# A change to a kernel

A Trainium2 kernel in raw Bass. Each change is traced through the code before it is run; then its result is given, and at the end why.

## The inputs

From the reference program:

~~~python
D_MODEL = 1024
BATCH = 1
SEQ = 512
DEPTH = 2
HEAD_DIM = 64
N_HEADS = D_MODEL // HEAD_DIM
SB_HEADS = N_HEADS // 2
NSA_HEADS = N_HEADS - SB_HEADS
NSA_KV_GROUPS = 2
FOX_HEADS = N_HEADS
CMP_LEN = 32
CMP_STRIDE = 16
SEL_LEN = 64
SEL_TOP = 16
WINDOW = 512
N_BRANCH = 3
Q_BLOCK = 128
ROPE_THETA = 500000.0
ROT_DIM = HEAD_DIM // 4
D_FF = 256 * ((8 * D_MODEL // 3 + 255) // 256)
CONV_WIDTH = 3
NORM_EPS = 1e-6
N_EVEN = (DEPTH + 1) // 2
N_ODD = DEPTH // 2
SB_W = SB_HEADS * HEAD_DIM
NSA_QW = NSA_HEADS * HEAD_DIM
NSA_KVW = NSA_KV_GROUPS * HEAD_DIM
EVEN_SPLITS = (SB_W, SB_W, SB_W, NSA_QW) + (NSA_KVW,) * 6 + (NSA_HEADS * N_BRANCH,)
EVEN_IN = sum(EVEN_SPLITS)
FOX_W = FOX_HEADS * HEAD_DIM
ODD_SPLITS = (FOX_W, FOX_W, FOX_W, FOX_HEADS)
ODD_IN = sum(ODD_SPLITS)
DEPTH_2 = 1
CTX_LEN = 256
GRID_W = 64
NA_HEADS = 8
NA_WIDTH = NA_HEADS * HEAD_DIM
NA_WIN_ROWS = 8
NA_WIN_COLS = 16
GM_GROUPS = 8
GM_CHUNK = 128
GM_WIDTH = D_MODEL // 2
PEER_HEADS = 8
EPS = 1e-6
def setup_inputs(seed=0):
    out = dict(first_inputs(seed))
    for name, value in second_inputs(seed + 1).items():
        if name != "x":
            out[name + "_2"] = value
    return out
def setup_inputs(seed=0):
    import zlib
    import numpy as np
    out = dict(_drawn_inputs(seed))
    spreads = {}
    factors = {'attn_norm': 2.957,
     'ev_cmp_pos_k': 8.0,
     'ffn_conv_b': 3.838,
     'final_norm': 2.691,
     'ctx_2': 6.579,
     'c_ctx_2': 4.355,
     'ada_b_2': 3.747,
     'norm1_g_2': 8.0,
     'norm2_g_2': 192.842,
     'na_rpb_2': 200.0,
     'gm_ln_g_2': 64.0,
     'gm_bs_2': 34.594,
     'w_proj_a_2': 2.861,
     'final_g_2': 178.181}
    for name, (base, spread) in spreads.items():
        noise = np.random.default_rng([zlib.crc32(name.encode()), seed]).standard_normal(out[name].shape)
        drawn = base * np.exp(spread * noise) if base else spread * noise
        out[name] = jnp.asarray(drawn.astype(out[name].dtype))
    for name, factor in factors.items():
        out[name] = (out[name] * factor).astype(out[name].dtype)
    return out
~~~

## The kernel

This version passes the check below. Parts that the changes do not touch are left out, as marked.

~~~python
import itertools
from contextlib import ExitStack
import numpy as np
import concourse.bass as bass
from concourse import mybir
F32 = mybir.dt.float32
F32R = mybir.dt.float32r
U32 = mybir.dt.uint32
F16 = mybir.dt.float16
ALU = mybir.AluOpType
ACT = mybir.ActivationFunctionType
AX = mybir.AxisListType
P = 128
D = 1024
KT = D // P
T = 512
TT = T // P
DH = 64
FF = 2816
FFT = FF // P
FFH = FFT // 2
# ... lines 22 to 28 left out
N_ADA = 6 * KT
# ... lines 30 to 33 left out
NA_BAND = 256
NA_CTX = NA_EDGE + T + NA_EDGE
CAND = ((0, 0, 2, 16), (32, 2, 4, 8), (48, 4, 8, 4), (64, 8, 16, 1))
# ... lines 37 to 63 left out
    def __init__(self, nc, stack, name, table, step=1):
        self.name, self.step, self.n = name, step, 0
# ... lines 66 to 68 left out
    def next(self, *event):
        self.n += self.step
        if event:
            self.marks[event] = self.n
        return self.sem, self.step
# ... lines 74 to 77 left out
    def at(self, *event):
        return self.sem, self.known[event] if self.known else 1
class Bank:
    def __init__(self, table, signals):
        self.known, self.signals, self.marks = table.get("taken", {}), signals, {}
    def taken(self, u, signal):
        self.marks[u] = (signal.name, signal.n)
    def at(self, u):
        name, n = self.known.get(u, ("act_done", 1))
        return self.signals[name].sem, n
def program(nc, io, table):
    top = ExitStack()
    te, ve, sc, gp, sy = nc.tensor, nc.vector, nc.scalar, nc.gpsimd, nc.sync
    signals = {}
    def signal(name, step=1):
# ... lines 93 to 96 left out
    w_hi_made, w_lo_made, w_used = signal("weights_hi"), signal("weights_lo"), signal("weights_used")
    bank_of = Bank(table, signals)
    def sb(stack, name, shape, dt=F32):
        return stack.enter_context(nc.sbuf_tensor(name, shape, dt))
    bank = [top.enter_context(nc.psum_tensor(f"bank{b}", [P, 512], F32)) for b in range(8)]
    lin = bank[0:2]
    s_bank, t_bank, o_bank, x_bank = bank[2:4], bank[4:6], bank[6], bank[7]
    o_banks = (o_bank, x_bank)
    WMAX = FFH * P
    w_raw = [sb(top, f"w_raw{s}", [P, WMAX if s < 2 else D]) for s in range(4)]
    w_hi = [sb(top, f"w_hi{s}", [P, WMAX], F32R) for s in range(2)]
    w_lo = [sb(top, f"w_lo{s}", [P, WMAX], F32R) for s in range(2)]
    x = sb(top, "x", [P, KT, T])
    h_hi = sb(top, "h_hi", [P, KT, T], F32R)
    h_lo = sb(top, "h_lo", [P, KT, T], F32R)
# ... lines 112 to 114 left out
    mod = sb(top, "mod", [P, N_ADA, 2])
    scaled_g = sb(top, "scaled_g", [P, 3, KT])
    sums = sb(top, "sums", [P, 2 * T])
    acc, nv = sums[:, 0:T], sums[:, T:2 * T]
    ny = sb(top, "norm_y", [P, T])
    hf = [sb(top, f"norm_h{s}", [P, T]) for s in range(2)]
    stat = sb(top, "stat", [P, 32])
# ... lines 122 to 133 left out
    taken_units = [0]
# ... lines 135 to 137 left out
        raw_slot.append(min(free, key=lambda s: seen.get(s, s - 4)))
# ... lines 139 to 151 left out
        U = list(range(a, a + n))
# ... lines 153 to 157 left out
    def split_hi(u):
        if u < n_units:
            s, n = u % 2, width(u)
            sc.wait_ge(*w_in[raw_slot[u]].at(u))
            if u >= 2:
                sc.wait_ge(*w_used.at(u - 2))
            sc.activation(w_hi[s][:, 0:n], w_raw[raw_slot[u]][:, 0:n], ACT.Copy).then_inc(*w_hi_made.next(u))
    def split_lo(u):
        if u < n_units:
            s, n = u % 2, width(u)
            ve.wait_ge(*w_hi_made.at(u))
            ve.tensor_tensor(w_lo[s][:, 0:n], w_raw[raw_slot[u]][:, 0:n], w_hi[s][:, 0:n], ALU.subtract).then_inc(*w_lo_made.next(u))
# ... lines 170 to 174 left out
    def unit(u, groups, ready=None, part=None):
# ... lines 176 to 179 left out
        step = 0
        for low in (False, True):
            if low:
                te.wait_ge(*w_lo_made.at(u))
            for out, blocks in groups:
                for k, (w, hi, lo) in enumerate(blocks):
                    if ready is not None and not low:
                        te.wait_ge(*ready(w))
                    wh, wl = w_hi[s][:, w * P:(w + 1) * P], w_lo[s][:, w * P:(w + 1) * P]
                    for wt, moving in (((wl, hi),) if low else ((wh, hi), (wh, lo))):
                        m = te.matmul(out, wt, moving, start=(not low and k == 0 and moving is hi), stop=(low and k == len(blocks) - 1))
                        step += 1
                        if low and out is groups[-1][0] and k == len(blocks) - 1:
                            m.then_inc(*(pe.next(*part) if part else w_used.next(u)))
                        if step % 3 == 0:
                            yield
    def late_unit(u, out, blocks, ready):
        s, last, step = u % 2, len(blocks) - 1, 0
        te.wait_ge(*w_hi_made.at(u))
        te.wait_ge(*bank_of.at(u - 2))
        for k, low in [(k, low) for low in (False, True) for k in range(last)] + [(last, False), (last, True)]:
            w, hi, lo = blocks[k]
            if low and k == 0:
                te.wait_ge(*w_lo_made.at(u))
            if not low:
                te.wait_ge(*ready(w))
            for moving in (hi,) if low else (hi, lo):
                m = te.matmul(out, (w_lo if low else w_hi)[s][:, w * P:(w + 1) * P], moving, start=(step == 0), stop=(step == 3 * last + 2))
                step += 1
                if step == 3 * len(blocks):
                    m.then_inc(*w_used.next(u))
                if step % 3 == 0:
                    yield
    def run(steps, n=1 << 30):
        for _ in range(n):
            if next(steps, "ended") == "ended":
                break
    h_blocks = [(k, h_hi[:, k, :], h_lo[:, k, :]) for k in range(KT)]
    def h_unit(u, ready=None):
        return unit(u, [(lin[u % 2][:, :], h_blocks)], ready)
    def ended(name):
        for s in (pe, dve, act, pool, w_used, w_lo_made):
            s.mark("end", name)
    def after(engine, name):
        for s in (pe, dve, act, pool, w_used, w_lo_made):
            sem, n = s.at("end", name)
            if n:
                engine.wait_ge(sem, n)
# ... lines 228 to 231 left out
    def inputs(name, gain):
# ... lines 233 to 250 left out
        ended("inputs")
    def parts_scalar(name, k, gain):
        sc.activation(h_hi[:, k, :], x[:, k, :], ACT.Identity, scale=gain(k)).then_inc(*act.next("h hi", name, k))
    def parts_vector(name, k, gain):
        ve.wait_ge(*act.at("h hi", name, k))
        ve.scalar_tensor_tensor(h_lo[:, k, :], x[:, k, :], gain(k), h_hi[:, k, :], ALU.mult, ALU.subtract).then_inc(*dve.next("h", name, k))
    def square_scalar(name, k):
        if k >= 2:
            sc.wait_ge(*pool.at("squares", name, k - 2))
        sc.activation(hf[k % 2][:, :], x[:, k, :], ACT.Square).then_inc(*act.next("square", name, k))
    def add_squares_pool(name):
        gp.memset(acc[:, :], 0.0).then_inc(*pool.next())
        for k in range(KT):
            gp.wait_ge(*act.at("square", name, k))
            gp.wait_ge(*pool.here())
            gp.tensor_tensor(acc[:, :], acc[:, :], hf[k % 2][:, :], ALU.add).then_inc(*pool.next("squares", name, k))
    def sums_tensor(name, squares):
        te.wait_ge(*pool.at("ones"))
        te.wait_ge(*pool.at("squares", squares, KT - 1))
        for j in range(TT):
            m = te.matmul(t_bank[0][:, j:j + 1], acc[:, j * P:(j + 1) * P], ones[:, 0:1], start=True, stop=True)
        m.then_inc(*pe.next(name, "sum"))
    def spread_tensor(name, diag, out, n=TT):
        te.wait_ge(*dve.at(name, "diag"))
        for j in range(n):
            m = te.matmul(out[:, j * P:(j + 1) * P], ones[:, :], diag[:, j * P:(j + 1) * P], start=True, stop=True)
        m.then_inc(*pe.next(name, "spread"))
    def root_scalar(name, y, t):
        sc.wait_ge(*dve.at(name, "recip"))
        sc.activation(y, t, ACT.Sqrt).then_inc(*act.next(name, "root"))
    def rstd_scalar(name):
        sc.preload_act_table_set("sqrt_and_others")
        root_scalar(name, stat[:, 8:12], stat[:, 4:8])
        sc.wait_ge(*pe.at(name, "spread"))
        sc.activation(ny[:, :], t_bank[1][:, :], ACT.Copy).then_inc(*act.next(name, "rstd"))
# ... lines 286 to 300 left out
    def rstd_vector(name):
        ve.wait_ge(*pe.at(name, "sum"))
        ve.tensor_scalar(stat[:, 0:4], t_bank[0][:, 0:4], 1.0 / D, EPS, ALU.mult, ALU.add).then_inc(*dve.next())
        inverse_root(name, stat[:, 0:4], stat[:, 4:8], stat[:, 8:12])
        diagonal(hf[0], stat[:, 8:12]).then_inc(*dve.next(name, "diag"))
    def first_two(name, squares, ua, ub):
        a, b = (h_unit(u, lambda k: dve.at("h", name, k)) for u in (ua, ub))
# ... lines 308 to 311 left out
        sums_tensor(name, squares)
        run(b, 2)
        spread_tensor(name, hf[0], t_bank[1])
        run(b)
    def first_units(name, squares, ua, ub):
        steps = h_unit(ua, lambda k: dve.at("h", name, k))
        run(steps, 6)
        sums_tensor(name, squares)
        run(steps)
        steps = h_unit(ub)
        run(steps, 5)
        spread_tensor(name, hf[0], t_bank[1])
        run(steps)
    def scaled(dst, lin_part, n=P):
        return ve.tensor_tensor(dst, lin_part, ny[0:n, :], ALU.mult)
    def shifted_scalar(name, k, hi, n, shift):
        sc.wait_ge(*dve.at(name, "scaled", k))
        sc.activation(hi[:, k, :], hf[k % 2][:, 0:n], ACT.Identity, bias=shift(k)).then_inc(*act.next(name, "hi", k))
    def shifted_vector(name, src, rows, hi, lo, n, gain, shift):
        for k in range(KT + 1):
            if k < KT:
                if k >= 2:
                    ve.wait_ge(*dve.at("h", name, k - 2))
                ve.scalar_tensor_tensor(hf[k % 2][:, 0:n], src[:, k, :], gain(k), rows, ALU.mult, ALU.mult).then_inc(*dve.next(name, "scaled", k))
# ... lines 336 to 364 stand in the diff
            sums_tensor(name, squares)
            spread_tensor(name, hf[0], t_bank[1])
        def scalar():
            after(sc, before)
            sc.preload_act_table_set("sqrt_and_others")
            root_scalar(name, stat[:, 8:12], stat[:, 4:8])
            for k in range(1, KT, 2):
                sc.wait_ge(*dve.at(name, "x", k))
                sc.dma_start(io["out"][:, k - 1:k + 1, :], x[:, k - 1:k + 1, :]).then_inc(*store.next("out", k))
            sc.wait_ge(*store.at("out", KT - 1))
        def vector():
            after(ve, before)
            rstd_vector(name)
            ve.wait_ge(*pe.at(name, "spread"))
            for k in range(KT):
                ve.scalar_tensor_tensor(x[:, k, :], x[:, k, :], gain(k), t_bank[1][:, :], ALU.mult, ALU.mult).then_inc(*dve.next(name, "x", k))
# ... lines 381 to 383 left out
        ended(name)
    def context_norm(ctx_name, cx, hc_hi, hc_lo):
        rows_c, total = s_bank[0][:, 0:CTX], t_bank[0][:, 16:16 + CTT]
        v, t, y = (twin[:, j * 12 + 4:j * 12 + 4 + CTT] for j in range(3))
        diag_c = hf[1]
        def tensor(n):
            if n == 0:
                te.wait_ge(*pool.at("ctx squares", KT - 1))
                for j in range(CTT):
                    m = te.matmul(total[:, j:j + 1], acc_c[:, j * P:(j + 1) * P], ones[:, 0:1], start=True, stop=True)
                m.then_inc(*pe.next(ctx_name, "sum"))
            if n == 2:
                te.wait_ge(*dve.at(ctx_name, "diag"))
                for j in range(CTT):
                    m = te.matmul(rows_c[:, j * P:(j + 1) * P], ones[:, :], diag_c[:, j * P:(j + 1) * P], start=True, stop=True)
                m.then_inc(*pe.next(ctx_name, "spread"))
        def scalar(n):
            if n == 1:
                sc.preload_act_table_set("sqrt_and_others")
                root_scalar(ctx_name, y, t)
            if n >= 4:
                for k in (2 * n - 8, 2 * n - 7):
                    shifted_scalar(ctx_name, k, hc_hi, CTX, lambda k: mod[:, k, 1:2])
        def vector(n):
            if n == 1:
                ve.wait_ge(*pe.at(ctx_name, "sum"))
                ve.tensor_scalar(v, total, 1.0 / D, EPS, ALU.mult, ALU.add).then_inc(*dve.next())
                inverse_root(ctx_name, v, t, y)
                diagonal(diag_c, y, CTT).then_inc(*dve.next(ctx_name, "diag"))
            if n >= 4:
                if n == 4:
                    ve.wait_ge(*pe.at(ctx_name, "spread"))
                for k in (2 * n - 8, 2 * n - 7):
                    if k >= 2:
                        ve.wait_ge(*dve.at("h", ctx_name, k - 2))
                    ve.scalar_tensor_tensor(hf[k % 2][:, 0:CTX], cx[:, k, :], scaled_g[:, 1, k:k + 1], rows_c, ALU.mult, ALU.mult).then_inc(*dve.next(ctx_name, "scaled", k))
                for k in (2 * n - 8, 2 * n - 7):
                    ve.wait_ge(*act.at(ctx_name, "hi", k))
                    ve.scalar_tensor_tensor(hc_lo[:, k, :], hf[k % 2][:, 0:CTX], mod[:, k, 1:2], hc_hi[:, k, :], ALU.add, ALU.subtract).then_inc(*dve.next("h", ctx_name, k))
        return tensor, scalar, vector
    def twin_norm(name, ctx_name, before, squares, U, hc_blocks):
        gain, shift = (lambda k: both_g[:, k:k + 1]), (lambda k: mod[:, k, 0:1])
        both_g = stat[:, 24:32]
        uq, uk, uv = U
        v, t, y = (st_n[:, j * 12:j * 12 + 12] for j, st_n in ((0, twin), (1, twin), (2, twin)))
        def tensor():
# ... lines 430 to 432 left out
            te.wait_ge(*pool.at("squares", squares, KT - 1))
            te.wait_ge(*pool.at("twin squares", KT - 1))
            for j in range(TT):
                te.matmul(t_bank[0][:, j:j + 1], acc[:, j * P:(j + 1) * P], ones[:, 0:1], start=True, stop=True)
            for j in range(TT):
                m = te.matmul(t_bank[0][:, TT + CTT + j:TT + CTT + j + 1], nv[:, j * P:(j + 1) * P], ones[:, 0:1], start=True, stop=True)
            m.then_inc(*pe.next(name, "sum"))
            run(unit(uv, [(o_bank[:, 0:CTX], hc_blocks)], None, ("na ctx sum", 2)))
            spread_tensor(name, hf[0], t_bank[1])
            te.wait_ge(*dve.at("final", "diag"))
            for j in range(TT):
                m = te.matmul(s_bank[1][:, j * P:(j + 1) * P], ones[:, :], acc[:, j * P:(j + 1) * P], start=True, stop=True)
            m.then_inc(*pe.next("final", "spread"))
        def scalar():
            split_hi(uv)
            after(sc, before)
            sc.preload_act_table_set("sqrt_and_others")
            root_scalar("final", y[:, 0:4], t[:, 0:4])
            root_scalar(name, y[:, 6:10], t[:, 6:10])
            sc.wait_ge(*pe.at("final", "spread"))
            sc.activation(ny[:, :], s_bank[1][:, :], ACT.Copy).then_inc(*act.next("final", "rstd"))
            for k in range(KT):
                shifted_scalar(name, k, h_hi, T, shift)
        def vector():
            after(ve, before)
            ve.tensor_tensor(both_g, col("final_norm", 0, KT), scaled_g[:, 0, :], ALU.mult).then_inc(*dve.next())
            split_lo(uv)
            ve.wait_ge(*pe.at(name, "sum"))
            ve.tensor_scalar(v[:, 0:4], t_bank[0][:, 0:4], 1.0 / D, EPS, ALU.mult, ALU.add).then_inc(*dve.next())
# ... lines 462 to 464 left out
            ve.scalar_tensor_tensor(v[:, 6:10], t_bank[0][:, 6:10], 1.0 / D, v[:, 6:10], ALU.mult, ALU.mult).then_inc(*dve.next())
# ... lines 466 to 470 left out
            diagonal(hf[0], y[:, 6:10]).then_inc(*dve.next(name, "diag"))
            diagonal(acc, y[:, 0:4]).then_inc(*dve.next("final", "diag"))
            ve.wait_ge(*pe.at(name, "spread"))
# ... lines 474 to 478 left out
    def final_x_pool(name):
        gp.wait_ge(*act.at("final", "rstd"))
        for k in range(KT):
            gp.wait_ge(*dve.at(name, "scaled", k))
            gp.tensor_scalar(x[:, k, :], x[:, k, :], col("final_norm", k), None, ALU.mult).then_inc(*pool.next())
            gp.wait_ge(*pool.here())
            gp.tensor_tensor(x[:, k, :], x[:, k, :], ny[:, :], ALU.mult).then_inc(*pool.next("final x", k))
    def out_scalar(name, U, then=None, gain=None, ahead=0):
# ... lines 487 to 494 left out
    def out_vector(name, U, then=None, gain=None, by=None, beside=None, ahead=0):
        for n, u in enumerate(U):
# ... lines 497 to 500 left out
            ve.wait_ge(*w_used.at(u))
            if by is None:
                ve.tensor_tensor(x[:, n, :], lin[u % 2][:, :], x[:, n, :], ALU.add).then_inc(*dve.next(name, "x", n))
            else:
                ve.scalar_tensor_tensor(x[:, n, :], lin[u % 2][:, :], by(n), x[:, n, :], ALU.mult, ALU.add).then_inc(*dve.next(name, "x", n))
# ... lines 506 to 511 left out
    def out_proj(name, before, hi, lo, ready, order, then, gain=None, by=None, U=None, begun=()):
        U = U or take(KT)
        blocks = [(k, hi[:, k, :], lo[:, k, :]) for k in order]
        def tensor():
            for n, u in enumerate(U):
                if n < len(begun):
                    run(begun[n])
                else:
                    run(unit(u, [(lin[u % 2][:, :], blocks)], ready if n == 0 else None))
        def scalar():
            out_scalar(name, U, then, gain, len(begun))
        def vector():
            out_vector(name, U, then, gain, by, ahead=len(begun))
        def gpsimd():
            after(gp, before)
            add_squares_pool(then)
        tensor()
        scalar()
        vector()
        gpsimd()
        ended(name)
# ... lines 533 to 538 left out
    def row_max(S, mx, nm, scale, guard=False):
# ... lines 540 to 554 left out
    def nsa(norm_name, st, o_hi, o_lo):
        names = ("gates", "k_cmp", "v_cmp", "k_sel", "k_win", "v_sel", "v_win")
        U, UQ = dict(zip(names, take(7))), take(4)
# ... lines 558 to 565 left out
        keys = [sb(st, f"k_branch{b}", [P, T]) for b in range(2)]
        vals = [sb(st, f"v_branch{b}", [P, TT, P]) for b in range(2)]
        raw = sb(st, "nsa_raw", [P, T])
# ... lines 569 to 575 left out
        first = ExitStack()
# ... lines 577 to 715 left out
        def tensor():
            query = None
            for g in range(slots + 3):
# ... lines 719 to 724 left out
                if g % 12 == 1 and p < 3:
                    query = h_unit(UQ[p + 1])
                for hh in range(2):
                    rows = head_rows(hh)
                    if g < slots:
# ... lines 730 to 733 left out
                        key = (kc, keys[0], keys[1])[b]
# ... lines 735 to 864 left out
    def pair_vector(U, buffers, s, name, p, gain=None, flip=False):
# ... lines 866 to 917 left out
                ve.scalar_tensor_tensor(scaled_g[:, s, :], mod[:, chunk * KT:(chunk + 1) * KT, c], 1.0, col(gain, 0, KT), ALU.add, ALU.mult).then_inc(*dve.next("scaled_g"))
            yield
        return tiles_gpsimd, rows_scalar, silu_scalar, products_vector
    def ffn(layer, norm_name, before, st, then, gain=None, context=None):
# ... lines 922 to 930 left out
        def tensor():
            for half, (U, V) in enumerate(halves):
                if half == 0:
                    first_units(norm_name, norm_name, U[0], U[1])
                for u in U[2 if half == 0 else 0:]:
                    run(h_unit(u))
                for n, u in enumerate(V):
                    ready = (lambda k: dve.at(name, "g", half, k)) if n == 0 else None
                    run(unit(u, [(lin[u % 2][:, :], g_blocks)], ready))
                    if half == 0 and context:
                        context[0](n)
        def scalar():
            for half, (U, V) in enumerate(halves):
                for f in range(FFH):
# ... lines 945 to 955 left out
                    bias = col("conv_b", layer * FFT + half * FFH + f)
# ... lines 957 to 1035 left out
                gp.tensor_tensor(acc[:, :], acc[:, :], hf[0][:, :], ALU.add).then_inc(*pool.next("squares", then, k))
# ... lines 1037 to 1045 left out
    def stacked_buffers(st, name, qf=None, kf=None, vT=None):
# ... lines 1047 to 1095 left out
    def stacked_vector(U, B, name, p, gain=None, flip=False):
# ... lines 1097 to 1130 left out
        U = [take(3) for _ in range(4)]
# ... lines 1132 to 1290 left out
        U = [take(3) for _ in range(8)]
# ... lines 1292 to 1482 left out
    def neighbour(norm_name, before, st, y_hi, y_lo, U, hc_blocks):
# ... lines 1484 to 1489 left out
        bias = [sb(st, f"na_bias{s}", [P, 2, NA_BAND]) for s in range(2)]
# ... lines 1491 to 1503 left out
        def first_tensor():
            uq, uk, uv = U[0]
            ready = lambda k: dve.at("h", norm_name, k)
# ... lines 1507 to 1718 left out
    def gating(before, V, st, y_hi, y_lo):
        U = take(CT)
# ... lines 1721 to 1763 left out
        def scalar():
# ... lines 1765 to 1768 left out
            for k, u in enumerate(V):
                if k > 1:
                    split_hi(u + 1)
                if k < 2:
                    sc.wait_ge(*dve.at("gv raw", k))
                    sc.activation(gv[:, k, :], hf[k][:, :], ACT.Gelu_apprx_tanh).then_inc(*act.next("gv", k))
                else:
                    sc.wait_ge(*w_used.at(u))
                    sc.activation(gv[:, k, :], lin[u % 2][:, :], ACT.Gelu_apprx_tanh).then_inc(*act.next("gv", k))
                    bank_of.taken(u, act)
            def gelu_u(k):
                u = U[k]
                split_hi(u + 1)
                sc.wait_ge(*w_used.at(u))
# ... lines 1783 to 1787 left out
            for k in range(CT):
# ... lines 1789 to 1791 left out
                sc.activation(hf[k % 2][:, :], gv[:, k, :], ACT.Square).then_inc(*act.next("gm", "square", k))
            sc.wait_ge(*w_used.at(U[2]))
# ... lines 1794 to 1799 left out
            sc.wait_ge(*w_used.at(U[3]))
# ... lines 1801 to 1803 left out
            for n in range(TT):
                sc.wait_ge(*pe.at("gv turned", n))
                sc.activation(vn[:, n, :], t_bank[n % 2][:, :], ACT.Copy).then_inc(*act.next("vn", n))
# ... lines 1807 to 1809 left out
            for k in range(CT):
                sc.wait_ge(*dve.at("gm mixed", k))
                sc.activation(y_hi[:, k, :], mix[k % 2][:, :], ACT.Copy).then_inc(*act.next("gm hi", k))
            gate_scalar("gb", 0, merge_b, hf[1])
        def vector():
# ... lines 1815 to 1821 left out
            for k in range(CT):
                ve.tensor_tensor(gv[:, k, :], gv[:, k, :], mean[:, :], ALU.subtract).then_inc(*dve.next("gm centred", k))
# ... lines 1824 to 1828 left out
            for k in range(CT):
                ve.scalar_tensor_tensor(gv[:, k, :], gv[:, k, :], col("ln_g", k), ny[:, :], ALU.mult, ALU.mult).then_inc(*dve.next())
# ... lines 1831 to 1834 left out
            for k in range(CT):
                t = mix[k % 2]
                ve.wait_ge(*pe.at("mixed", k))
                ve.tensor_tensor(t[:, :].rearrange("p (n q) -> p n q", n=TT), s_bank[k % 2][:, :].rearrange("p (n q) -> p n q", n=TT),
# ... lines 1839 to 1841 left out
                ve.wait_ge(*act.at("gm hi", k))
                ve.tensor_tensor(y_lo[:, k, :], t[:, :], y_hi[:, k, :], ALU.subtract).then_inc(*dve.next("gm", k))
# ... lines 1844 to 1846 left out
        ended("gating")
    def merge(before, st, a_hi, a_lo, b_hi, b_lo, m_hi, m_lo):
        U = [take(3) for _ in range(KT)]
        ga, gb = hf
# ... lines 1851 to 1853 left out
        def tensor():
            for n, (ua, ub, uc) in enumerate(U):
                if n:
                    run(h_unit(ua))
                    run(h_unit(ub))
                    te.wait_ge(*dve.at("merge b", n - 1))
                run(unit(uc, [(lin[uc % 2][:, :], [(k, a_hi[:, k, :], a_lo[:, k, :]) for k in range(CT)]),
                              (x_bank[:, :], [(CT + k, b_hi[:, k, :], b_lo[:, k, :]) for k in range(CT)])], None if n else made))
        def scalar():
            for n, (ua, ub, uc) in enumerate(U):
                if n:
                    split_hi(ua + 1)
                    gate_scalar("ga", n, ua, ga)
                    split_hi(ub + 1)
                    gate_scalar("gb", n, ub, gb)
                split_hi(uc + 1)
                if n == 0:
                    after(sc, before)
                sc.wait_ge(*dve.at("merged", n))
                sc.activation(m_hi[:, n, :], mm[:, :], ACT.Copy).then_inc(*act.next("m hi", n))
        def vector():
            after(ve, before)
            for n, (ua, ub, uc) in enumerate(U):
                for u in (ua, ub, uc)[0 if n else 1:]:
                    split_lo(u + 1)
                ve.wait_ge(*w_used.at(uc))
                ve.wait_ge(*act.at("gb", n))
                ve.tensor_tensor(ga[:, :], lin[uc % 2][:, :], ga[:, :], ALU.mult).then_inc(*dve.next("merge a", n))
                bank_of.taken(uc, dve)
                ve.tensor_tensor(gb[:, :], x_bank[:, :], gb[:, :], ALU.mult).then_inc(*dve.next("merge b", n))
                ve.wait_ge(*dve.here())
                ve.tensor_tensor(mm[:, :], ga[:, :], gb[:, :], ALU.add).then_inc(*dve.next("merged", n))
                ve.wait_ge(*act.at("m hi", n))
                ve.tensor_tensor(m_lo[:, n, :], mm[:, :], m_hi[:, n, :], ALU.subtract).then_inc(*dve.next("m", n))
# ... lines 1888 to 1890 left out
        ended("merge")
# ... lines 1892 to 1895 left out
    dense = slice(P, T)
    hd_blocks = [(k, h_hi[:, k, dense], h_lo[:, k, dense]) for k in range(KT)]
    def hd_unit(u):
        return unit(u, [(lin[u % 2][:, 0:TD], hd_blocks)])
    def ahead_scalar(U, stage, first):
        for n, u in enumerate(U, first):
# ... lines 1902 to 1904 left out
            sc.wait_ge(*w_used.at(u))
            if n >= 2:
                sc.wait_ge(*u_out[b].at(n - 2))
            sc.activation(stage[b][:, :], lin[u % 2][:, 0:TD], ACT.Copy).then_inc(*act.next("ahead", n))
            bank_of.taken(u, act)
            sc.wait_ge(*act.here())
            sc.dma_start(u_dram[n], stage[b][:, :]).then_inc(*u_out[b].next(n))
            yield
    def top16(rows):
        for vals, index, src, work in rows:
            ve.max(vals[0], src).then_inc(*dve.next())
        ve.wait_ge(*dve.here())
        for vals, index, src, work in rows:
            ve.max_index(index[0], vals[0], src).then_inc(*dve.next())
            ve.match_replace(work, vals[0], src, -3e38).then_inc(*dve.next())
        ve.wait_ge(*dve.here())
        for vals, index, src, work in rows:
            ve.max(vals[1], work).then_inc(*dve.next())
# ... lines 1923 to 1972 stand in the diff
                    for n0 in range(0, TT, 2):
                        ve.wait_ge(*dve.here())
                        top16([((vals[:, n, j - 1, 0:8], vals[:, n, j - 1, 8:16]), (index[:, n, j - 1, 0:8], index[:, n, j - 1, 8:16]),
                                ps[(j - 1) % 2][:, n, :], work[n % 2][:, 0:P]) for n in (n0, n0 + 1)])
                    dve.mark("key tops", j - 1)
        def gpsimd():
            after(gp, before)
            gp.wait_ge(*w_lo_made.at(U[1]))
            for u in U[1:]:
                split_lo_pool(u + 1)
        tensor()
        scalar()
        vector()
        gpsimd()
        ended("keys")
    iota_in = loaded("iota_in")
    def combine(before, st, vals, index, work, stage, iota, gT, iT, jT, less_g, less_i, own_h, own_g, own_e, first_rows):
        U = take(40)
# ... lines 1991 to 2000 left out
        step = [sb(st, f"idx_step{half}", [P, K16, H8], F16) for half in range(2)]
# ... lines 2002 to 2008 left out
        def turn_res(i):
# ... lines 2010 to 2012 left out
            for n in range(3):
                m = te.transpose(t_bank[0][:, n * P:(n + 1) * P], res[i % 2][:, n, :], ident[:, :])
            m.then_inc(*pe.next("slots", i))
        def tensor():
            for n, u in enumerate(U):
                run(hd_unit(u))
                if n == 4:
                    after(te, before)
                    te.wait_ge(*dve.at("whole h"))
                    for k in range(KT):
                        m = te.transpose(o_banks[k // 4][:, k % 4 * P:(k % 4 + 1) * P], whole_h[:, k, :], ident[:, :])
                    m.then_inc(*pe.next("whole h"))
                if n == 24:
                    turn_res(1)
                if n == 36:
                    turn_res(2)
            turn_res(3)
        def take_res(i):
            sc.wait_ge(*pe.at("slots", i))
            for n, dst, scale in ((0, gT, 1.0), (1, iT, 1.0), (2, jT, 1.0), (0, less_g, -1.0), (1, less_i, -1.0)):
                sc.activation(dst[:, (i - 1) * P:i * P], t_bank[0][:, n * P:(n + 1) * P], ACT.Copy, scale=scale).then_inc(*act.next("slots", i))
        def scalar():
# ... lines 2035 to 2039 left out
            sc.preload_act_table_set("exp_and_others")
            run(more, 2)
            sc.wait_ge(*slot16_in.at("in"))
            for half in range(2):
                sc.activation(places[half][:, :, :], slot16[:, half * K16:(half + 1) * K16].unsqueeze(2).to_broadcast([P, K16, HK]),
                              ACT.Copy).then_inc(*act.next("places", half))
# ... lines 2046 to 2050 left out
            for half in range(2):
                sc.activation(own_h[:, half * KT // 2:(half + 1) * KT // 2, :], o_banks[half][:, :].rearrange("p (k c) -> p k c", c=P), ACT.Copy).then_inc(*act.next("own h"))
# ... lines 2053 to 2064 left out
        def vector():
            after(ve, before)
            ve.tensor_tensor(whole_h[:, :, :], h_hi[:, :, 0:P], h_lo[:, :, 0:P], ALU.add).then_inc(*dve.next("whole h"))
            def finish(i):
# ... lines 2069 to 2071 left out
                ve.tensor_reduce(rs[:, :], g3, AX.X, ALU.add).then_inc(*dve.next())
# ... lines 2073 to 2084 left out
            for i in range(TT):
# ... lines 2086 to 2088 left out
                for at, lo, hi, n in CAND:
                    ve.tensor_tensor(cand[:, :, at:at + (hi - lo) * n].rearrange("p h (a b) -> p h a b", b=n),
                                     v4[:, :, 0, lo:hi].unsqueeze(3).to_broadcast([P, H8, hi - lo, n]),
                                     v4[:, :, 1, 0:n].unsqueeze(2).to_broadcast([P, H8, hi - lo, n]), ALU.add).then_inc(*dve.next())
# ... lines 2093 to 2102 left out
                ve.tensor_copy(step[1][:, :, :].rearrange("p a h -> p h a"), i4[:, :, 1, :]).then_inc(*dve.next())
                ve.wait_ge(*dve.here())
                for n, (at, by) in enumerate(((32, -8.0), (48, -4.0), (64, -3.0))):
                    ve.tensor_scalar(past[n][:, :], posf[:, :], float(at), by, ALU.is_ge, ALU.mult).then_inc(*dve.next())
# ... lines 2107 to 2109 left out
                ve.tensor_tensor(steps[:, :, 1:K16], idxf[:, :, 1:K16], idxf[:, :, 0:K16 - 1], ALU.subtract).then_inc(*dve.next())
# ... lines 2111 to 2151 left out
    def scatter(before, st, stage, iota, gT, iT, jT, less_g, less_i):
        U = take(16)
        HOLD = 5
        A = [sb(st, f"oneA{b}", [P, 4, P]) for b in range(HOLD)]
# ... lines 2156 to 2160 left out
        def tensor():
            after(te, before)
            for s in range(groups):
                if s % 6 == 0:
                    more = hd_unit(U[s // 6])
                te.wait_ge(*dve.at("one A", s))
                te.wait_ge(*act.at("last one A", s))
                te.wait_ge(*(pool if s % 2 else dve).at("one B", s))
                if s >= 4:
                    te.wait_ge(*act.at("G", s - 4))
                for n in range(4):
                    m = te.matmul(banks[s % 4][:, n * P:(n + 1) * P], B[s % HOLD][:, n, :], A[s % HOLD][:, n, :], start=True, stop=True)
                m.then_inc(*pe.next("G", s))
                run(more, (2, 1, 1, 2, 1, 2)[s % 6])
        def scalar():
# ... lines 2176 to 2178 left out
            def last_one(s):
                if s < groups:
# ... lines 2181 to 2187 left out
                    sc.activation(A[s % HOLD][:, 3, :], away[s % 2][:, :], ACT.Relu, scale=less_g[:, t:t + 1],
                                  bias=gT[:, t:t + 1]).then_inc(*act.next("last one A", s))
# ... lines 2190 to 2257 left out
    def experts(before, st, ring, own_h, own_g, own_e):
# ... lines 2259 to 2265 left out
        e_parts = [[sb(st, f"e_{n}{b}", [P, KT, TD], F32R) for n in ("hi", "lo")] for b in range(2)]
# ... lines 2267 to 2302 left out
        def tensor():
            after(te, before)
            for n, (g, U, V) in enumerate(whole):
                for u in U:
                    run(hd_unit(u))
                out_units(V, g, *e_parts[0])
                if n in FILLS:
                    out_units(ahead[FILLS[n]], FILLS[n], *e_parts[1])
# ... lines 2311 to 2367 left out
        def scalar():
# ... lines 2369 to 2375 left out
            for i, (g, U, V) in enumerate(whole):
# ... lines 2377 to 2385 left out
                for n, u in enumerate(V):
# ... lines 2387 to 2391 left out
                    if i == len(whole) - 1:
# ... lines 2393 to 2395 left out
                        sc.activation(hf[n % 2][:, :], x[:, n, :], ACT.Square).then_inc(*act.next("square", "peer", n))
# ... lines 2397 to 2401 left out
        def add_out(n, u, g):
            ve.wait_ge(*w_used.at(u))
            ve.scalar_tensor_tensor(x[:, n, dense], lin[u % 2][:, 0:TD], mod[:, 5 * KT + n, 0:1], x[:, n, dense], ALU.mult, ALU.add).then_inc(*dve.next("peer", "x", g, n))
# ... lines 2405 to 2490 left out
        ended("peer")
    acc_c = sb(top, "acc_c", [P, CTX])
    twin = sb(top, "twin_stat", [P, 36])
    def ctx_squares(cx, cx_in):
        gp.memset(acc_c[:, :], 0.0).then_inc(*pool.next())
        gp.wait_ge(*cx_in.at("in"))
        for k in range(KT):
# ... lines 2498 to 2501 left out
            gp.tensor_tensor(acc_c[:, :], acc_c[:, :], s, ALU.add).then_inc(*pool.next("ctx squares", k))
# ... lines 2503 to 2505 left out
    with ExitStack() as st:
# ... lines 2507 to 2513 left out
        out_proj("ev_out", "stick", o_hi, o_lo, *even_blocks, "ffn_norm0", ffn_gain[0], U=V, begun=begun)
    with ExitStack() as st:
        ffn(0, "ffn_norm0", "ev_out", st, "attn1", attn_gain[1])
    with ExitStack() as st:
# ... lines 2518 to 2521 left out
        out_proj("od_out", "fox", o_hi, o_lo, lambda k: dve.at("fx out", k), range(KT), "ffn_norm1", ffn_gain[1], U=V, begun=begun)
    with ExitStack() as st:
# ... lines 2524 to 2527 left out
        gp.wait_ge(*act.at("ffn_norm1", "rstd"))
        ctx_squares(cx, cx_in)
        hc_hi = sb(st, "hc_hi", [P, KT, CTX], F32R)
        hc_lo = sb(st, "hc_lo", [P, KT, CTX], F32R)
        hc_blocks = [(k, hc_hi[:, k, :], hc_lo[:, k, :]) for k in range(KT)]
        with ExitStack() as s2:
            ffn(1, "ffn_norm1", "od_out", s2, "final", context=context_norm("ctx", cx, hc_hi, hc_lo))
        ya = [sb(st, f"ya{p}", [P, CT, T], F32R) for p in range(2)]
        with ExitStack() as s2:
            UN = [take(3) for _ in range(4)]
            UN[0] = [UN[0][2], UN[0][0], UN[0][1]]
            twin_norm("norm1", "ctx", "ffn1", "final", UN[0], hc_blocks)
            V = neighbour("norm1", "ctx", s2, *ya, UN, hc_blocks)
        yb = [sb(st, f"yb{p}", [P, CT, T], F32R) for p in range(2)]
        with ExitStack() as s2:
            gating("neighbour", V, s2, *yb)
        with ExitStack() as s2:
# ... lines 2545 to 2552 stand in the diff
        s1 = ExitStack()
        stage = [sb(s1, f"u_stage{b}", [P, TD]) for b in range(2)]
        slots = [sb(s1, "iota", [P, P])] + [sb(s1, n, [P, TD]) for n in ("gT", "iT", "jT", "less_g", "less_i")]
        with ExitStack() as s2:
# ... lines 2557 to 2563 stand in the diff
        s1.close()
        experts("scatter", st, ring, *own)
    y_out = signal("y_out", 16)
    norm_out("final_g", "peer", "peer", lambda k: col("final_g", k), y_out)
    assert taken_units[0] == n_units
    found = {name: s.marks for name, s in signals.items()}
    found["taken"] = bank_of.marks
    top.close()
    return found
def units_of(w, blocks=KT):
    k, n = w.shape
    return w.reshape(blocks, P, n // P, P).transpose(2, 1, 0, 3).reshape(n // P, P, blocks * P)
def padded(w, n=P):
    out = np.zeros((w.shape[0], n), w.dtype)
    out[:, :w.shape[1]] = w
    return out
def by_tile(v):
    return v.reshape(-1, P).T
def tables():
# ... lines 2583 to 2607 left out
    for first in (0, 16, DH - 16):
        c, other = (first + own_col)[:, None], (first - 8 + off)[None, :]
# ... lines 2610 to 2618 left out
    first = [at + (a - lo) * n for at, lo, hi, n in CAND for a in range(lo, hi)]
    put("slot16", np.broadcast_to(np.array(first + list(range(16)), np.float32), (P, 32)))
# ... lines 2621 to 2655 left out
    U = a["peer_u_2"][0].reshape(PEER_GROUPS, 8, P, KT, P).transpose(0, 1, 4, 3, 2).reshape(PEER_GROUPS, 8, P, D)
# ... lines 2657 to 2669 left out
    for name, key in (("attn_norm", "attn_norm"), ("ffn_norm", "ffn_norm"), ("final_norm", "final_norm"), ("norm1", "norm1_g_2"),
                      ("norm2", "norm2_g_2"), ("final_g", "final_g_2"), ("conv_w", "ffn_conv_w"), ("conv_b", "ffn_conv_b"),
                      ("ada_b", "ada_b_2"), ("ln_g", "gm_ln_g_2")):
# ... lines 2673 to 2677 left out
    for name, key in (("pe_k", "ev_cmp_pos_k"), ("pe_v", "ev_cmp_pos_v")):
# ... lines 2679 to 2681 left out
    for n, key in enumerate(("ev_cmp_w_k", "ev_cmp_w_v")):
# ... lines 2683 to 2712 left out
~~~

## The check

Each version is built for the chip and then run in the instruction-level simulator with its race detector on. The run must end, and the outputs must be finite and agree with the reference within bounds. A version can fail by a data race, a semaphore race, a deadlock, NaN or inf, wrong values, a read of memory that it has not written, or a refusal by the build. The simulator fills memory that was never written with NaN and refuses most reads of bytes that still belong to an earlier tile. The race detector takes semaphore waits and drains, with what follows from them, as order. Queue order serves between TensorE's matmuls and transposes, except in the row-tile case below; on another engine it does not order a compute instruction's write after an earlier compute instruction's read, whatever the distance. It also counts as data races, when nothing orders them, two engines on one PSUM bank and 32-partition quadrant, reads included; two matmuls from different row tiles of one tiling mode into one bank and quadrant; and two Pool instructions in which different Q7 cores both read or both write the same 16 partitions, the cores being counted from each operand's start partition. A wait on an engine's compute instruction covers its earlier compute instructions. Most reads of SBUF or PSUM bytes last written under another tensor's name are refused, padding included.

## Change 1, to the kernel above

~~~diff
--- before.py
+++ after.py
@@ -336,29 +336,6 @@
             if k:
                 ve.wait_ge(*act.at(name, "hi", k - 1))
                 ve.scalar_tensor_tensor(lo[:, k - 1, :], hf[(k - 1) % 2][:, 0:n], shift(k - 1), hi[:, k - 1, :], ALU.add, ALU.subtract).then_inc(*dve.next("h", name, k - 1))
-    def norm(name, before, squares, gain, shift):
-        nxt = taken_units[0]
-        def tensor():
-            after(te, before)
-            sums_tensor(name, squares)
-            spread_tensor(name, hf[0], t_bank[1])
-        def scalar():
-            split_hi(nxt + 1)
-            after(sc, before)
-            sc.preload_act_table_set("sqrt_and_others")
-            root_scalar(name, stat[:, 8:12], stat[:, 4:8])
-            for k in range(KT):
-                shifted_scalar(name, k, h_hi, T, shift)
-        def vector():
-            after(ve, before)
-            split_lo(nxt + 1)
-            rstd_vector(name)
-            ve.wait_ge(*pe.at(name, "spread"))
-            shifted_vector(name, x, t_bank[1][:, :], h_hi, h_lo, T, gain, shift)
-        tensor()
-        scalar()
-        vector()
-        ended(name)
     def norm_out(name, before, squares, gain, store):
         def tensor():
             after(te, before)
@@ -1923,50 +1900,118 @@
         ve.wait_ge(*dve.here())
         for vals, index, src, work in rows:
             ve.max_index(index[1], vals[1], work).then_inc(*dve.next())
-    def keys(before, st, vals, index, work):
+    def block_unit(u, ready, used=None):
+        s = u % 2
+        te.wait_ge(*w_hi_made.at(u))
+        te.wait_ge(*w_lo_made.at(u))
+        te.wait_ge(*bank_of.at(u - 2))
+        for k in range(KT):
+            te.wait_ge(*ready(k))
+            wt = slice(k * P, (k + 1) * P)
+            te.matmul(lin[s][:, :], w_hi[s][:, wt], h_hi[:, k, :], start=(k == 0), stop=False)
+            te.matmul(lin[s][:, :], w_hi[s][:, wt], h_lo[:, k, :], start=False, stop=False)
+            m = te.matmul(lin[s][:, :], w_lo[s][:, wt], h_hi[:, k, :], start=False, stop=(k == KT - 1))
+            if used:
+                m.then_inc(*pe.next(used, k))
+            yield
+    def keys(before, raw, st, vals, index, work):
+        name, gain, shift = "keys norm", (lambda k: scaled_g[:, 2, k:k + 1]), (lambda k: mod[:, 3 * KT + k, 0:1])
         U = take(16)
         keysT = sb(st, "keysT", [P, 16, P])
         qT = [sb(st, f"pq{j}", [P, T]) for j in range(2)]
         ps = [sb(st, f"ps{j}", [P, TT, P]) for j in range(2)]
         keys_in = loaded("keys_in")
+        shift_parts = sb(st, "shift_parts", [P, KT, 2], F32R)
+        shift_sum, shift_col = t_bank[0][:, 8:12], stat[:, 16:18]
+        def shift_tensor(n, u):
+            te.wait_ge(*dve.at("shift parts"))
+            step = 0
+            for k in range(KT):
+                for w in (w_hi, w_lo):
+                    m = te.matmul(shift_sum[:, 2 * n:2 * n + 2], w[u % 2][:, k * P:(k + 1) * P], shift_parts[:, k, :], start=(step == 0), stop=(step == 2 * KT - 1))
+                    step += 1
+            m.then_inc(*w_used.next(u))
         def tensor():
-            firsts = [h_unit(u, lambda k: dve.at("h", before, k)) for u in U[:2]]
+            first, second = (block_unit(u, lambda k: dve.at("h", raw, k), used) for u, used in ((U[0], None), (U[1], "raw used")))
+            run(first, 5)
+            after(te, before)
+            sums_tensor(name, raw)
+            run(first)
+            shift_tensor(0, U[0])
+            run(second, 2)
+            spread_tensor(name, hf[0], t_bank[1])
+            run(second)
+            shift_tensor(1, U[1])
+            shared = [h_unit(u, lambda k: dve.at("h", name, k)) for u in U[2:4]]
             for _ in range(5):
-                run(firsts[0], 1)
-                run(firsts[1], 1)
-            for j in range(17):
+                run(shared[0], 1)
+                run(shared[1], 1)
+            for j in range(2, 17):
                 if j < 16:
-                    run(firsts[j] if j < 2 else h_unit(U[j]))
-                if j:
-                    b = (j - 1) % 2
-                    te.wait_ge(*act.at("query", j - 1))
+                    run(shared[j - 2] if j < 4 else h_unit(U[j]))
+                for i in (0, 1) if j == 2 else (j - 1,):
+                    te.wait_ge(*act.at("query", i))
                     te.wait_ge(*keys_in.at("in"))
-                    if j >= 3:
-                        te.wait_ge(*act.at("key scores", j - 3))
+                    if i >= 2:
+                        te.wait_ge(*act.at("key scores", i - 2))
                     for n in range(TT):
-                        m = te.matmul(t_bank[b][:, n * P:(n + 1) * P], qT[b][:, n * P:(n + 1) * P], keysT[:, j - 1, :], start=True, stop=True)
-                    m.then_inc(*pe.next("key scores", j - 1))
+                        m = te.matmul(t_bank[i % 2][:, n * P:(n + 1) * P], qT[i % 2][:, n * P:(n + 1) * P], keysT[:, i, :], start=True, stop=True)
+                    m.then_inc(*pe.next("key scores", i))
         def scalar():
+            split_hi(U[1])
             after(sc, before)
             sc.dma_start(keysT[:, :, :], io["keys"]).then_inc(*keys_in.next("in"))
-            for j in range(17):
+            sc.activation(shift_parts[:, :, 0], mod[:, 3 * KT:4 * KT, 0], ACT.Copy).then_inc(*act.next("shift hi"))
+            sc.preload_act_table_set("sqrt_and_others")
+            root_scalar(name, stat[:, 8:12], stat[:, 4:8])
+            split_hi(U[2])
+            sc.wait_ge(*pe.at(name, "spread"))
+            sc.activation(ny[:, :], t_bank[1][:, :], ACT.Copy).then_inc(*act.next(name, "rstd"))
+            for k in range(KT):
+                sc.wait_ge(*pe.at("raw used", k))
+                shifted_scalar(name, k, h_hi, T, shift)
+                if k == 4:
+                    split_hi(U[3])
+            for j in range(2):
+                sc.wait_ge(*dve.at("query shift"))
+                sc.activation(qT[j][:, :], qT[j][:, :], ACT.Identity, bias=shift_col[:, j:j + 1]).then_inc(*act.next("query", j))
+            for j in range(2, 17):
                 if j < 16:
                     u = U[j]
-                    if j:
+                    if j >= 3:
                         split_hi(u + 1)
                     sc.wait_ge(*w_used.at(u))
-                    if j >= 2:
-                        sc.wait_ge(*pe.at("key scores", j - 2))
+                    sc.wait_ge(*pe.at("key scores", j - 2))
                     sc.activation(qT[j % 2][:, :], lin[u % 2][:, :], ACT.Copy).then_inc(*act.next("query", j))
                     bank_of.taken(u, act)
-                if j:
-                    b = (j - 1) % 2
-                    sc.wait_ge(*pe.at("key scores", j - 1))
-                    if j >= 3:
-                        sc.wait_ge(*dve.at("key tops", j - 3))
-                    sc.activation(ps[b][:, :, :], t_bank[b][:, :].rearrange("p (n k) -> p n k", n=TT), ACT.Copy).then_inc(*act.next("key scores", j - 1))
+                for i in (0, 1) if j == 2 else (j - 1,):
+                    sc.wait_ge(*pe.at("key scores", i))
+                    if i >= 2:
+                        sc.wait_ge(*dve.at("key tops", i - 2))
+                    sc.activation(ps[i % 2][:, :, :], t_bank[i % 2][:, :].rearrange("p (n k) -> p n k", n=TT), ACT.Copy).then_inc(*act.next("key scores", i))
+        def query_vector(j):
+            ve.wait_ge(*w_used.at(U[j]))
+            ve.tensor_tensor(qT[j][:, :], lin[U[j] % 2][:, :], ny[:, :], ALU.mult).then_inc(*dve.next("raw query", j))
+            bank_of.taken(U[j], dve)
         def vector():
             after(ve, before)
+            ve.wait_ge(*act.at("shift hi"))
+            ve.tensor_tensor(shift_parts[:, :, 1], mod[:, 3 * KT:4 * KT, 0], shift_parts[:, :, 0], ALU.subtract).then_inc(*dve.next("shift parts"))
+            split_lo(U[1])
+            rstd_vector(name)
+            ve.wait_ge(*act.at(name, "rstd"))
+            query_vector(0)
+            for k in range(KT + 1):
+                if k == 3:
+                    query_vector(1)
+                    ve.tensor_reduce(shift_col, shift_sum.rearrange("p (j q) -> p j q", q=2), AX.X, ALU.add).then_inc(*dve.next("query shift"))
+                if k < KT:
+                    if k >= 2:
+                        ve.wait_ge(*dve.at("h", name, k - 2))
+                    ve.scalar_tensor_tensor(hf[k % 2][:, :], x[:, k, :], gain(k), ny[:, :], ALU.mult, ALU.mult).then_inc(*dve.next(name, "scaled", k))
+                if k:
+                    ve.wait_ge(*act.at(name, "hi", k - 1))
+                    ve.scalar_tensor_tensor(h_lo[:, k - 1, :], hf[(k - 1) % 2][:, :], shift(k - 1), h_hi[:, k - 1, :], ALU.add, ALU.subtract).then_inc(*dve.next("h", name, k - 1))
             for j in range(17):
                 if j:
                     ve.wait_ge(*act.at("key scores", j - 1))
@@ -2545,8 +2590,8 @@
             m_hi = sb(s2, "m_hi", [P, KT, T], F32R)
             m_lo = sb(s2, "m_lo", [P, KT, T], F32R)
             merge("gating", s2, *ya, *yb, m_hi, m_lo)
-            out_proj("out2", "merge", m_hi, m_lo, lambda k: dve.at("m", k), range(KT), "norm2", by=lambda n: mod[:, 2 * KT + n, 0:1])
-    norm("norm2", "out2", "norm2", lambda k: scaled_g[:, 2, k:k + 1], lambda k: mod[:, 3 * KT + k, 0:1])
+            out_proj("out2", "merge", m_hi, m_lo, lambda k: dve.at("m", k), range(KT), "norm2",
+                     lambda k: scaled_g[:, 2, k:k + 1], by=lambda n: mod[:, 2 * KT + n, 0:1])
     with ExitStack() as st:
         ring = [sb(st, f"own_row{r}", [P, D]) for r in range(RING)]
         own = sb(st, "own_h", [P, KT, P]), sb(st, "own_g", [P, HK]), sb(st, "own_e", [P, HK], U32)
@@ -2557,7 +2602,7 @@
             tops = sb(s2, "pvals", [P, TT, 16, K16]), sb(s2, "pindex", [P, TT, 16, K16], U32)
             work = [sb(s2, f"pwork{j}", [P, 256]) for j in range(2)]
             with ExitStack() as s3:
-                keys("norm2", s3, *tops, work)
+                keys("out2", "norm2", s3, *tops, work)
             combine("keys", s2, *tops, work, stage, *slots, *own, lambda: first_rows(ring, own[2]))
         with ExitStack() as s2:
             scatter("combine", s2, stage, *slots)
~~~

### Trace

1. Hunks in order.
   - `norm` is deleted, and with it the separate norm2 phase: its sums, spread, shift and `split_hi/split_lo(nxt + 1)`.
   - `block_unit` is new: three matmuls per k into `lin[s]`, with an optional `pe` event per k.
   - `keys` takes `raw`. It adds `shift_parts` [P, 8, 2] F32R, `shift_sum` = `t_bank[0][:, 8:12]` and `shift_col` = `stat[:, 16:18]`. Its first two units run on raw parts in `h_hi/h_lo`, while the norm's statistics run in `t_bank[0]`, `t_bank[1]`, `hf` and `ny`.
   - `out_proj("out2", ...)` is given a gain, so it writes raw parts under event "norm2".
   - The call becomes `keys("out2", "norm2", ...)`.

2. Algebra. The raw parts are x·gain. Query j < 2 is `lin * ny` plus W^T·shift, since h = x·gain·rstd + shift and rstd varies by token, which is the column. `ny` holds the spread rstd on all partitions. The four products W_hi·s_hi, W_hi·s_lo, W_lo·s_hi and W_lo·s_lo land in two columns, and `tensor_reduce` over q=2 adds them. This is arithmetically right.

3. Weight slots: does dropping `norm` lose the splits for U[1]? `split_hi(U[1])` opens `scalar` and waits on `w_used(U[1]-2)`, the last out_proj unit. `split_lo(U[1])` is in `vector`. `split_hi(U[2])` waits on `w_used(U[0])`, which `shift_tensor(0, U[0])` raises by `m.then_inc(*w_used.next(u))`. `split_hi(U[3])`, at k=4, waits on `w_used(U[1])` from `shift_tensor(1)`. From j=3 on, `split_hi(u + 1)` prepares U[4] onward. On the Pool side, the printed loop begins with `split_lo_pool(U[2])`. Every unit has its split.

4. Is there a cycle? `shift_tensor(0)` needs "shift parts", which needs "shift hi" from ScalarE, issued before `root_scalar`. `root_scalar` needs "recip", which needs the sum, and the sum is issued before the shift. `query_vector(0)` needs `w_used(U[0])`. `spread_tensor` needs "diag", which VectorE makes before `query_vector(0)`. ScalarE's `split_hi(U[2])` needs only the shift. The scaled loop at k=3 needs `w_used(U[1])`, which needs the second unit on raw parts only. ScalarE at k=0 waits for `raw used` 0, which is raised without any normed part. No cycle appears on the printed lines.

5. Overwriting raw parts. ScalarE writes `h_hi[:, k, :]` after `pe.at("raw used", k)`, raised on the last of unit U[1]'s three matmuls for k. Unit U[0] precedes it on the same queue. VectorE writes `h_lo[:, k-1, :]` after `act.at(name, "hi", k - 1)`, so it inherits that wait. The old readers are covered.

6. PSUM bank `t_bank[0]`. The tensor queue issues
   - `run(first, 5)`, then `after(te, before)`;
   - `sums_tensor(name, raw)`, four matmuls into `t_bank[0][:, 0:4]`, raising (name, "sum");
   - `run(first)`, k = 5, 6, 7, nine matmuls into `lin`;
   - `shift_tensor(0, U[0])`, 16 matmuls into `t_bank[0][:, 8:10]`, all 128 partitions.

   The VectorE queue issues the `shift_parts` subtraction, `split_lo(U[1])`, then `rstd_vector`: `ve.wait_ge(*pe.at(name, "sum"))` and `ve.tensor_scalar(stat[:, 0:4], t_bank[0][:, 0:4], ...)`. Both touch one bank and the same four quadrants. The question is whether anything orders the VectorE read before the PE write.

7. The waits on the tensor queue between the sum and the shift matmuls are, for k = 5, 6, 7, `te.wait_ge(*ready(k))`, that is `dve.at("h", raw, k)`, raised in out_proj. In `shift_tensor` the only wait is `te.wait_ge(*dve.at("shift parts"))`. That event takes its `dve` count in `vector` before `split_lo(U[1])` and before `rstd_vector`, so the statistics read has a higher count and the wait does not reach it. `block_unit` for U[0] waited on its own weights and on `bank_of.at(U[0] - 2)`, all earlier. The first wait that covers the VectorE read is `dve.at(name, "diag")` in `spread_tensor`, and that stands after `run(second, 2)`, after `shift_tensor(0)`.

8. The other direction: could the read come ordered after the shift matmuls? VectorE waits on (name, "sum"), which is raised before them, and on nothing from `shift_tensor(0)` until `query_vector(0)` waits on `w_used(U[0])`, after the read. So neither order is enforced. Disjoint columns do not help: the Trainium skill's PSUM page says a TensorE write and a VectorE read in one bank and quadrant collide even at disjoint columns, and that the chip does not arbitrate. Nine matmuls of 512 columns lie between, but that is time, not order.

9. Remaining places. `shift_tensor(1)` follows "diag" on the tensor queue, so the read is closed for it. Its `start=True` clears bits in the bank, but group 0 is already complete and its data stays. The `tensor_reduce` of `shift_sum` follows `w_used(U[1])`. Key score 0 into `t_bank[0]` waits on `act.at("query", 0)`, which waits on "query shift". Key score 1 into `t_bank[1]` comes after query 1, which ScalarE issues after its copy to `ny`, and a wait on an engine's compute instruction covers its earlier compute instructions. The diagonal in `hf[0]` follows the sum, which follows the last Pool square.

10. Operands. `shift_parts` is written in column 0 by ScalarE and column 1 by VectorE before any read, and the growth is 64 bytes per partition. The new PSUM operands are read by VectorE one at a time, and nothing on Pool reads PSUM.

11. Weighing: algebra, splits and hand-overs close. The pair in steps 6 to 8 is unordered on every schedule, because the needed wait comes only at "diag". The expected failure is a bank conflict between the first shift matmuls and the statistics read, met before the queries are formed.

Verdict before the run: it fails with a data race (chance of passing: 5 in 100).

### Result

The version failed with a data race.

~~~text
PsumBankConflict: PSUM bank conflict (core 0): DVE READ(bank4) and the earlier PE WRITE(bank4) both use PSUM bank 4, partitions 0-31, and nothing orders them: the earlier instruction is PE instruction #7841 and engine DVE is only synchronized with PE instructions through #7823.
Prior Instruction I-17525 :  PE Matmult out=[dt.float32@bank4_set+8:[[512, 128], [1, 2]]] in=[dt.float32r@shift_parts_set+8:[[16, 128], [1, 2]], dt.float32r@w_hi0_set+512:[[1408, 128], [1, 128]]] start_tensor_calc=False stop_tensor_calc=False tile_size=(128, 128) tile_position=(0, 0) 
Current Instruction I-18282 : DVE TensorScalarPtr wait:S[pe_done]>=665 out=[dt.float32@stat_set:[[32, 128], [1, 4]]] in=[dt.float32@bank4_set:[[512, 128], [1, 4]], 0.0009765625, 0.000001] op0=AluOpType.mult reverse0=False op1=AluOpType.add reverse1=False apply_transpose=False is_tensor_scalar_addr=False is_scalar_tensor_tensor=False is_tensor_tensor_scan=False negate_second_output=False  update:S[dve_done]++1
~~~

## Trying a fix

Steps 6 to 8 found it: PE I-17525 is `shift_tensor(0, U[0])`, DVE I-18282 the statistics read, both in bank 4. DVE knows PE only through #7823; the write is #7841. TensorE must wait for that read; "recip", later on VectorE, covers it.

~~~diff
--- before.py
+++ after.py
@@ -1926,4 +1926,5 @@
         def shift_tensor(n, u):
             te.wait_ge(*dve.at("shift parts"))
+            te.wait_ge(*dve.at(name, "recip"))
             step = 0
             for k in range(KT):
~~~

"recip" follows the statistics read on VectorE, so the shift matmuls come after it. It needs the sum, `split_hi(U[1])` and "shift hi", all issued without the shift, so no cycle appears. Its name is already used by `root_scalar`. No count or space changes. The remaining risk is a fault that the conflict hid in the later handovers of `keys`, in the left-out lines, or in the values; steps 2 to 5, 9 and 10 find none. Chance of passing: 86 in 100.

The patched version passed the check.

The pass confirms that the wait for "recip" puts the first shift matmuls behind the statistics read without a deadlock; it was not run on a chip. This is a cure. That `inverse_root` raises "recip" rests on left-out lines, though its call follows the read. The wait also takes in the reciprocal, a little more order than the read needs, and gives up the overlap of the first shift with it. By the printed waits, `shift_tensor(0, U[0])` could instead stand after `spread_tensor`; that was not run.

## Why change 1 failed

The check and the Trainium skill's PSUM page judge a TensorE write and a VectorE read by bank and quadrant, so a new result in spare columns needs an order against readers of the old one. In `norm`, `spread_tensor` followed `sums_tensor` directly and waited for "diag", and no matmul into `t_bank[0]` stood between them.

A chip could be harmed: the page says that a collision raises an error and mostly gives the reader wrong data.

The trace in hindsight. The forecast was right, and steps 6 to 8 decided it. The patched version passed, so the check found no second fault behind the first.

Step 4, "needs only the shift": `split_hi` also waits on `w_in[raw_slot[u]].at(u)`, and it is queued behind `root_scalar`. Step 4, "needs the second unit on raw parts only": `w_used(U[1])` is raised in `shift_tensor(1, U[1])`, queued behind `spread_tensor`, so it also needs "diag". No cycle follows from either, and the patched version ran to its end.

Step 8, "on nothing from `shift_tensor(0)` until `query_vector(0)`": `ve.wait_ge(*act.at(name, "rstd"))` comes first and follows from "spread", which stands after `shift_tensor(0)`. It is still after the read, so the finding holds.

Step 7 rests on left-out lines for where `dve.at("h", raw, k)` is raised. The failing run confirms that those waits do not cover the read.

To carry over. When a change places a new matmul result in spare columns of a PSUM bank whose earlier result another engine still reads, in the same 32-partition quadrant, find what orders the two: a TensorE wait, before the new matmuls, that covers that read directly or through other waits, or a wait before the read that covers the new matmuls. Disjoint columns do not help.
